# A change to a kernel

A Trainium2 kernel in raw Bass. Each change is traced through the code before it is run; then its result is given, and at the end why.

## The inputs

From the reference program:

~~~python
D_MODEL = 1024
BATCH = 1
SEQ = 1024
DEPTH = 1
DA_HEADS = 4
DA_HEAD_DIM = 64
DA_V_DIM = 2 * DA_HEAD_DIM
DA_QK_WIDTH = DA_HEADS * 2 * DA_HEAD_DIM
DA_WIDTH = DA_HEADS * DA_V_DIM
Q_BLOCK = 128
HB_HEADS = 4
HB_HEAD_DIM = 64
HB_WIDTH = HB_HEADS * HB_HEAD_DIM
MAX_NEG_LOGIT = 80.0
GC_HEADS = 4
GC_KEY_DIM = 32
GC_VAL_DIM = 64
GC_KEY_WIDTH = GC_HEADS * GC_KEY_DIM
GC_WIDTH = GC_HEADS * GC_VAL_DIM
GC_GATE_RANK = 16
GC_GATE_NORMALIZER = 16.0
CHUNK = 64
N_BRANCH = 3
D_FF = 4 * D_MODEL
N_MOD = 6
EPS = 1e-6
IN_SIZES = (DA_QK_WIDTH, DA_QK_WIDTH, DA_WIDTH,
            HB_WIDTH, HB_WIDTH, HB_WIDTH, HB_WIDTH, HB_WIDTH,
            GC_KEY_WIDTH, GC_KEY_WIDTH, GC_WIDTH, GC_WIDTH,
            GC_GATE_RANK, GC_GATE_RANK,
            N_BRANCH * D_MODEL)
D_IN = (2 * DA_QK_WIDTH + DA_WIDTH + 5 * HB_WIDTH + 2 * GC_KEY_WIDTH + 2 * GC_WIDTH
        + 2 * GC_GATE_RANK + N_BRANCH * D_MODEL)
DEPTH_2 = 2
HEAD_DIM = 64
ROPE_THETA = 500000.0
GRID_W = 64
def setup_inputs(seed=0):
    out = dict(first_inputs(seed))
    for name, value in second_inputs(seed + 1).items():
        if name != "x":
            out[name + "_2"] = value
    return out
def setup_inputs(seed=0):
    import zlib
    import numpy as np
    out = dict(_drawn_inputs(seed))
    spreads = {}
    factors = {'diff_subln_g': 4.325,
     'hgrn_norm_g': 4.165,
     'gla_gate_b': 4.848,
     'gla_norm_g': 4.706,
     'norm_mix_2': 2.85,
     'even_gmlp_norm_2': 4.384,
     'even_b_spatial_2': 4.292,
     'odd_cq_norm_2': 8.0,
     'odd_ckv_norm_2': 8.0,
     'odd_dq_norm_2': 8.0,
     'odd_dk_norm_2': 8.0,
     'final_norm_2': 2.837}
    for name, (base, spread) in spreads.items():
        noise = np.random.default_rng([zlib.crc32(name.encode()), seed]).standard_normal(out[name].shape)
        drawn = base * np.exp(spread * noise) if base else spread * noise
        out[name] = __import__('jax').numpy.asarray(drawn.astype(out[name].dtype))
    for name, factor in factors.items():
        out[name] = (out[name] * factor).astype(out[name].dtype)
    return out
~~~

## The kernel

This version passes the check below. Parts that the changes do not touch are left out, as marked.

~~~python
import concourse.bass as bass
from concourse import mybir
from concourse.alu_op_type import AluOpType as ALU
from contextlib import ExitStack
import numpy as np
F32 = mybir.dt.float32
F32R = mybir.dt.float32r
U32 = mybir.dt.uint32
U8 = mybir.dt.uint8
ACT = mybir.ActivationFunctionType
AX = mybir.AxisListType
P = 128
S = 1024
D = 1024
NT = S // P
KD = D // P
HALF = 512
EPS = 1e-6
# ... lines 19 to 24 stand in the diff
    def __enter__(self):
        return self
    def __exit__(self, *exc):
        self.ctx.__exit__(*exc)
        self.nc.clear_and_free_semaphores(self.sems)
        self.nc.all_engine_barrier()
    def sb(self, name, shape, dt=F32):
        return self.ctx.enter_context(self.nc.sbuf_tensor(f"{self.name}_{name}", shape, dt))
    def ps(self, name, shape):
        return self.ctx.enter_context(self.nc.psum_tensor(f"{self.name}_{name}", shape, F32))
    def sem(self, name):
        self.sems.append(self.nc.alloc_semaphore(f"{self.name}_{name}"))
        return self.sems[-1]
    def block(self):
        return self.ctx.enter_context(self.nc.Block())
class Steps:
    def __init__(self, eng, sem):
        self.eng, self.sem, self.n, self.base = eng, sem, 0, 0
# ... lines 43 to 48 left out
    def turned(self, turns):
        assert self.n - self.start == self.per, (self.n - self.start, self.per)
        self.n, self.base = self.start + self.per * turns, 0
class Ring:
    def __init__(self, nc, ctx, w_all):
        self.w, self.total = w_all, w_all.shape[0]
        self.buf, self.buf_r = twin_buffer(nc, ctx, "ring", [P, RING, SLOT])
        self.ready = [ctx.enter_context(nc.semaphore(f"slot_ready{j}")) for j in range(RING)]
# ... lines 57 to 63 left out
        first, self.used = self.used, self.used + count
        return first
    def slot(self, g, k, n):
        return self.buf[:, g % RING, 0:k * n].rearrange("p (k n) -> p k n", k=k)
    def wait(self, eng, g, i=0, per=0):
        assert per % RING == 0
        eng.wait_ge(self.ready[g % RING], i * (per // RING * 16) + 16 * (g // RING + 1))
# ... lines 71 to 74 left out
        def load(g, row, freed):
            if freed is not None:
                sp.wait_ge(self.free, freed)
            sp.dma_start(self.buf[:, g % RING, :], self.w[row, :, :]).then_inc(self.ready[g % RING], 16)
# ... lines 79 to 91 left out
def twin_buffer(nc, ctx, name, shape):
    with nc.sbuf_tensor(f"{name}_r", shape, F32R) as reduced:
        pass
    return ctx.enter_context(nc.sbuf_tensor(name, shape, F32)), reduced
def split(step, dve, x, high, low):
    step(dve.tensor_copy(high, x))
    return dve.tensor_tensor(low, x, high.bitcast(F32), ALU.subtract)
def three_passes(pe, out, left, right, start, stop):
    (lh, ll), (rh, rl) = left, right
    pe.matmul(out, lh, rh, start=start, stop=False)
    pe.matmul(out, lh, rl, start=False, stop=False)
    return pe.matmul(out, ll, rh, start=False, stop=stop)
# ... lines 104 to 106 left out
        first = m["ring"].take(NCH)
# ... lines 108 to 113 left out
        ss, rs = st.sb("ss", [P, NT]), st.sb("rs", [P, NT])
# ... lines 115 to 120 left out
        x_in = [st.sem(f"x_in{t}") for t in range(NT)]
# ... lines 122 to 124 left out
        shift, scale = flat[:, 0:D], flat[:, D:2 * D]
        def slot(c):
            return m["ring"].slot(first + c, KD, HALF)
# ... lines 128 to 219 left out
def norm_stage(nc, m, name, src, gain, out=None):
    with Stage(nc, name) as st:
        turned, K2 = out is None, KD // 2
        x, g, junk = st.sb("x", [P, NT, D]), st.sb("gain", [P, D]), st.sb("junk", [P, D])
        ss, rs = st.sb("ss", [P, NT]), st.sb("rs", [P, NT])
        TP = st.ps("tp", [P, 2, KD, P])
        gain_in, squared, mean_in, root, h_ready, turned_up, act_took, dve_took, stored, stepped = (
            st.sem(s) for s in ("gain_in", "squared", "mean_in", "root", "h_ready", "turned_up", "act_took", "dve_took",
                                "stored", "stepped"))
        x_in = [st.sem(f"x_in{t}") for t in range(NT)]
# ... lines 230 to 272 left out
                    dve.tensor_copy(m["hT"][:, K2:KD, (t - 3) * P:(t - 2) * P], TP[:, (t - 3) % 2, K2:KD, :])\
# ... lines 274 to 292 left out
def group_squares(step, dve, x, tmp, ss):
    step(dve.tensor_tensor(tmp, x, x, ALU.mult))
    step(dve.tensor_reduce(ss, tmp, AX.X, ALU.add))
def rope(step, dve, x1, x2, cos, sin, tmp):
    a, b, c, d = tmp
    dve.tensor_tensor(a, x1, cos, ALU.mult)
    dve.tensor_tensor(b, x2, sin, ALU.mult)
    dve.tensor_tensor(c, x1, sin, ALU.mult)
    step(dve.tensor_tensor(d, x2, cos, ALU.mult))
    dve.tensor_tensor(x1, a, b, ALU.subtract)
    step(dve.tensor_tensor(x2, c, d, ALU.add))
class Attention:
    def __init__(self, st, units, maps, scale, bias=None):
        self.units, self.maps, self.scale, self.bias = units, maps, scale, bias
        self.n_sc = 2 * maps
        self.S = st.ps("scores", [P, 4, HALF])
        self.TP = st.ps("turned", [P, NT, P])
# ... lines 310 to 386 left out
    def dve(self, dve, i, step, out, bias=None, minus_lam=None):
        U, M = self.units, self.maps
        for u in range(-1, U + 1):
# ... lines 390 to 413 left out
            if u >= 1:
# ... lines 415 to 417 left out
                src = self.O[:, w % 2, 0:dst.shape[-1]]
# ... lines 419 to 426 left out
def turn_over(pe, psum, src, ident, done, free, tiles=range(KD)):
    for t in range(NT):
# ... lines 429 to 432 left out
        ins.then_inc(done, 1)
def take_turned(act, psum, dst, done, free, tiles=range(KD)):
    ks = slice(tiles[0], tiles[-1] + 1)
# ... lines 436 to 487 stand in the diff
        @block.gpsimd
        def _(pool):
# ... lines 490 to 504 left out
        def _(pe):
            pe.wait_ge(m["ident_in"], 16)
# ... lines 507 to 521 stand in the diff
                if n >= 1:
                    i = n - 1
                    pe.wait_ge(x_ready, i + 1)
                    if i >= 2:
                        pe.wait_ge(y_in, i - 1)
                    for j in range(NB):
# ... lines 528 to 535 stand in the diff
                        act.wait_ge(xt_done, n - 2)
# ... lines 537 to 545 stand in the diff
                    if i >= 2:
                        act.wait_ge(y_stored[i % 2], 16 * (i // 2))
                    act.activation(y[:, i % 2, :, :], TP[:, i % 2, 0:NB * P].rearrange("p (j n) -> p j n", n=P),
                                   ACT.Copy).then_inc(y_in, 1)
        @block.vector
# ... lines 551 to 565 stand in the diff
                if t == 1 and s_ + 1 < NS:
# ... lines 567 to 593 stand in the diff
        QR, KR, RO = 256, 128, 32
        LOW, WIDE, NB, HEADS, VW = QR + KR + RO, 3 * P + 64, 3, 6, 64
        N = 2 * NT
        first = m["ring"].take(1)
        slots = [(first + j) % RING for j in range(RING)]
        buf, buf_r = m["ring"].buf, m["ring"].buf_r
        widths = (LOW, WIDE, WIDE)
        low = buf[:, slots[3], 0:NT * LOW].rearrange("p (t c) -> p t c", c=LOW)
        h_high = st.sb("h_high", [P, KD, S], F32R)
        h_low = m["hT_r"]
        w_high = st.sb("w_high", [P, 2, KD * WIDE], F32R)
# ... lines 605 to 608 left out
        A, TP, CT = st.ps("acc", [P, 4, HALF]), st.ps("tp", [P, 2, HALF]), st.ps("ct", [P, 2, HALF])
        (par_in, h_cast, h_split, w_cast, w_split, low_done, low_in, low_ready, ct_done, ct_in, ct_used, done, x_in,
         x_ready, xt_done, y_in, root_in, root, lroot_in, lroot, stepped) = (
            st.sem(s_) for s_ in ("par_in", "h_cast", "h_split", "w_cast", "w_split", "low_done", "low_in", "low_ready",
                                  "ct_done", "ct_in", "ct_used", "done", "x_in", "x_ready", "xt_done", "y_in",
                                  "root_in", "root", "lroot_in", "lroot", "stepped"))
        w_in = [st.sem(f"w_in{s_}") for s_ in range(2)]
        v_stored = [st.sem(f"v_stored{b}") for b in range(3)]
        y_stored = [st.sem(f"y_stored{b}") for b in range(2)]
        trig = [st.sb(f"t{j}", [P, NT * 16]) for j in range(4)]
        gq, gk = st.sb("gq", [P, 64]), st.sb("gk", [P, 64])
        gcq, gckv = st.sb("gcq", [P, QR]), st.sb("gckv", [P, KR])
        cos, sin = st.sb("cos", [P, NT * 16]), st.sb("sin", [P, NT * 16])
        params = list(zip(trig, (m["cos_row"], m["sin_row"], m["cos_col"], m["sin_col"])))
        params += [(gq, m["odd_dq_norm_2"]), (gk, m["odd_dk_norm_2"]), (gcq, m["odd_cq_norm_2"]),
                   (gckv, m["odd_ckv_norm_2"]), (cos, m["cos_mla"]), (sin, m["sin_mla"])]
        tmp = st.sb("tmp", [P, 4, P])
        ss, ssl = st.sb("ss", [P, 2, HEADS]), st.sb("ssl", [P, 2, NT])
# ... lines 627 to 706 left out
            def cast_h(q):
                toks = slice(q * 2 * P, (q + 1) * 2 * P)
                act.activation(h_high[:, :, toks], m["hT"][:, :, toks], ACT.Copy).then_inc(h_cast, 1)
# ... lines 710 to 752 left out
            def low_h(q):
                toks = slice(q * 2 * P, (q + 1) * 2 * P)
                dve.wait_ge(h_cast, q + 1)
                dve.tensor_tensor(h_low[:, :, toks], m["hT"][:, :, toks], h_high[:, :, toks].bitcast(F32), ALU.subtract)\
                   .then_inc(h_split, 1)
# ... lines 758 to 818 left out
        w, w_low = twin_buffer(nc, st.ctx, "mla_w", [P, 8, WH])
        w_high = st.sb("w_high", [P, 8, WH], F32R)
# ... lines 821 to 824 left out
        cos, sin = st.sb("cos", [P, NT * 16]), st.sb("sin", [P, NT * 16])
        tmp = st.sb("tmp", [P, 4, G * 16])
        A, TP = st.ps("acc", [P, 4, HALF]), st.ps("tp", [P, 2, 2 * G, P])
        w_in, par_in, w_cast, w_split, done, x_in, x_ready, xt_done, y_in, stepped = (
            st.sem(s_) for s_ in ("w_in", "par_in", "w_cast", "w_split", "done", "x_in", "x_ready", "xt_done", "y_in",
                                  "stepped"))
# ... lines 831 to 921 left out
        even, mla = kind == "even", kind == "mla"
        PAIRS, K0 = {"even": (6, 0), "mla": (4, 0), "gqa": (4, 4)}[kind]
        N = PAIRS * NT
        scale = 96.0 ** -0.5 if mla else 0.125
# ... lines 926 to 940 left out
        TP = st.ps("turned", [P, 2, 4, P])
# ... lines 942 to 948 left out
        LOADS = 1 if even else 2
# ... lines 950 to 1125 left out
                    dve.tensor_tensor(m["hT"][:, K0 + p, o:o + 2 * P], OR[:, g % 2, 0:2 * P], rsb[:], ALU.mult)\
# ... lines 1127 to 1130 left out
        buf, buf_r = m["ring"].buf, m["ring"].buf_r
        w_high = st.sb("w_high", [P, 2, SLOT], F32R)
# ... lines 1133 to 1137 left out
        turned, o_cast, o_split, w_cast, w_split, u_done, u_free, sig_done, summed, stepped = (
            st.sem(x) for x in ("turned", "o_cast", "o_split", "w_cast", "w_split", "u_done", "u_free", "sig_done",
                                "summed", "stepped"))
# ... lines 1141 to 1240 left out
        NS, N, KEEP = 5, 3 * NT, 3
        buf, buf_r = m["ring"].buf, m["ring"].buf_r
        h_high = buf_r[:, 2:4, :].rearrange("p a n -> p (a n)").rearrange("p (k s) -> p k s", k=KD)
        more, more_r = twin_buffer(nc, st.ctx, "diff_gemm_more", [P, 2, SLOT])
        raw = [t_[:, b, :] for t_ in (buf, more) for b in range(2)]
        low = [t_[:, b, :] for t_ in (buf_r, more_r) for b in range(2)]
        h_low = m["hT_r"]
        w_high = st.sb("w_high", [P, 2, SLOT], F32R)
        x = st.sb("x", [P, KEEP, HALF])
        A = st.ps("acc", [P, 4, HALF])
        w_cast, w_split, done, x_in = (st.sem(s_) for s_ in ("w_cast", "w_split", "done", "x_in"))
        w_in = [st.sem(f"w_in{b}") for b in range(RING)]
        stored = [st.sem(f"stored{b}") for b in range(KEEP)]
        LAST = [NT + 4 * s_ for s_ in range(NS)]
        WIDE = [HALF] + [2 * P] * 4
# ... lines 1256 to 1335 left out
def diff_stage(nc, m):
    with Stage(nc, "diff") as st:
# ... lines 1338 to 1348 left out
        lam, lprod, ss = st.sb("lam", [P, 4]), st.sb("lprod", [P, 2, 64]), st.sb("ss", [P, NT * H])
        SA = st.ps("scores", [P, 4, HALF])
        TP = st.ps("turned", [P, 2, 4, P])
        O = st.ps("outs", [P, 2, HALF])
        (par_in, v_in, high, low, scored, shifted, exped, mixed, t_done, ev, pv_done, normed, root_in, root, stepped) = (
            st.sem(x) for x in ("par_in", "v_in", "high", "low", "scored", "shifted", "exped", "mixed", "t_done", "ev",
                                "pv_done", "normed", "root_in", "root", "stepped"))
# ... lines 1356 to 1360 left out
            def load(h):
                if h >= 2:
                    sp.wait_ge(scored, 2 * NT * (h - 1))
                sp.dma_start(qk[:, h % 2, :, :], m["qkT"][2 * h:2 * h + 2, :, :].rearrange("a p n -> p a n"))\
                  .then_inc(qk_in[h % 2], 16)
                if h >= 2:
                    sp.wait_ge(shifted, 2 * NT * (h - 1))
                sp.dma_start(table[:, h % 2, :], m["alibi"][h, :, :]).then_inc(table_in[h % 2], 16)
# ... lines 1369 to 1447 left out
        def _(dve):
# ... lines 1449 to 1496 left out
                    dve.tensor_scalar(m["oN"][:, w % NT, (w // NT) * P:(w // NT + 1) * P], O[:, w % 2, 0:P],
                                      ri[:, c:c + 1], None, ALU.mult).then_inc(normed, 1)
            dve.wait_ge(normed, N)
            dve.wait_ge(pv_done, N)
            sq = sc[:, :, :].rearrange("p a n -> p (a n)").rearrange("p (t g c) -> p t g c", g=H, c=P)
            o = m["oN"][:, :, 0:H * P].rearrange("p t (g c) -> p t g c", c=P)
            s2 = ss[:, :].rearrange("p (t g) -> p t g", g=H)
            group_squares(step, dve, o, sq, s2)
            dve.tensor_scalar(ss[:], ss[:], 1.0 / P, EPS, ALU.mult, ALU.add).then_inc(root_in, 1)
            step(dve.tensor_scalar(g_sub[:], g_sub[:], 1.0 - LAM_INIT, None, ALU.mult))
            dve.wait_ge(root, 2)
# ... lines 1508 to 1514 stand in the diff
        KEEP, mod = 3, scale is not None
        buf, buf_r = m["ring"].buf, m["ring"].buf_r
        slots = [(first + half) % RING for half in range(2)]
        w_high = st.sb("w_high", [P, 2, SLOT], F32R)
        o_high, o_low = st.sb("o_high", [P, 2, KD, P], F32R), m["hT_r"]
        x, h = st.sb("x", [P, KEEP, D]), st.sb("h", [P, 2, D])
        g = st.sb("gain", [P, D])
        sc, sh, gt = h[:, 1, :], st.sb("shift", [P, D]), st.sb("gate", [P, D])
        ss, rs = st.sb("ss", [P, NT]), st.sb("rs", [P, NT])
        TP, Y, TH = st.ps("tp", [P, 2, KD, P]), st.ps("y_ps", [P, 2, HALF]), st.ps("th", [P, KD, P])
        (par_in, o_turned, o_cast, o_split, w_cast, w_split, done, y_free, added, squared, mean_in, root, h_ready,
# ... lines 1526 to 1531 stand in the diff
        n_par = 16 * (1 + 2 * mod + (gate is not None))
        kt = slice(turned[0], turned[-1] + 1) if turned else None
        ks = slice(0, KD - len(turned)) if len(turned) < KD else None
        block = st.block()
        def toks(t):
            return slice(t * P, (t + 1) * P)
# ... lines 1538 to 1540 left out
        def _(sp):
            def load(t):
                if t >= KEEP:
                    sp.wait_ge(stored[t % KEEP], 16 * (t // KEEP))
                    sp.wait_ge(h_ready, t - KEEP + 1)
                sp.dma_start(x[:, t % KEEP, :], src[t * P:(t + 1) * P, :]).then_inc(x_in[t % KEEP], 16)
# ... lines 1547 to 1609 left out
        def _(act):
# ... lines 1611 to 1620 left out
            for half in range(2):
                m["ring"].wait(act, first + half)
                for j in range(2):
                    act.activation(piece(w_high, half, half, j), piece(buf, half, slots[half], j), ACT.Copy)\
                       .then_inc(w_cast, 1)
            for t in range(NT + 2):
                if t + 1 < NT:
# ... lines 1628 to 1634 stand in the diff
                    act.activation(h[:, i % 2, :], x[:, i % KEEP, :], ACT.Square, accum_out=ss[:, i:i + 1]).then_inc(squared, 1)
                    act.wait_ge(mean_in, i + 1)
                    act.activation(rs[:, i:i + 1], ss[:, i:i + 1], ACT.Sqrt).then_inc(root, 1)
        @block.vector
        def _(dve):
# ... lines 1640 to 1670 left out
            for half in range(2):
                for j in range(2):
                    dve.wait_ge(w_cast, 2 * half + j + 1)
                    dve.tensor_tensor(piece(buf_r, half, slots[half], j), piece(buf, half, slots[half], j),
                                      piece(w_high, half, half, j).bitcast(F32), ALU.subtract).then_inc(w_split, 1)
# ... lines 1676 to 1681 stand in the diff
                    add(i, 1)
                    dve.wait_ge(squared, i + 1)
                    dve.tensor_scalar(ss[:, i:i + 1], ss[:, i:i + 1], 1.0 / D, EPS, ALU.mult, ALU.add).then_inc(mean_in, 1)
# ... lines 1685 to 1689 left out
                        step(ins)
                        ins = dve.tensor_tensor(h[:, i % 2, :], h[:, i % 2, :], sh[:], ALU.add)
# ... lines 1692 to 1699 stand in the diff
def mlp_ahead(m):
    def first_loads(sp):
# ... lines 1702 to 1707 stand in the diff
        buf, buf_r = m["ring"].buf, m["ring"].buf_r
        x = st.sb("x", [P, NT, D])
        gt = st.sb("gt", [P, D])
        y = st.sb("y", [P, 2, HALF])
        r = st.sb("relu", [P, 2, HALF])
        w_first, w_high = twin_buffer(nc, st.ctx, "mlp_w_high", [P, 2, SLOT])
        lent = w_first[:, 0, :].rearrange("p (a d) -> p a d", d=D)
# ... lines 1715 to 1732 stand in the diff
        def _(sp):
            sp.dma_start(x[:], m["x1"].rearrange("(t p) d -> p t d", p=P)).then_inc(x_in, 16)
            sp.dma_start(gt[:], m["mod"][0:1, 5 * D:6 * D].to_broadcast([P, D])).then_inc(x_in, 16)
# ... lines 1736 to 1745 left out
        def _(pool):
            for t in range(NT):
                pool.wait_ge(x1_ready, t + 1)
                pool.dma_start(m["x1"][t * P:(t + 1) * P, :], x[:, t, :]).then_inc(stored, 16)
# ... lines 1750 to 1756 stand in the diff
                    f, th = n // 2, n % 2
# ... lines 1758 to 1763 stand in the diff
                    ins.then_inc(z_done, 1)
                pe.wait_ge(w_split, i * 2 + 2)
            def output(i, n, half, t):
                if n >= 4:
                    pe.wait_ge(y_free, i * NY + (n - 3))
                for k in range(F):
# ... lines 1770 to 1773 left out
                    toks, cols = slice(t * P, (t + 1) * P), slice(half * HALF, (half + 1) * HALF)
# ... lines 1775 to 1791 left out
            for t in range(NT):
                for half in range(2):
                    output(TURNS - 1, 2 * t + half, half, t)
                if t >= 2:
# ... lines 1796 to 1803 stand in the diff
                    act.wait_ge(r_free, i * NZ + (n + 1))
                    act.activation(r[:, n % 2, :], Z[:, n % 4, :], ACT.Relu).then_inc(z_free, 1)
            def squares(t, which):
# ... lines 1807 to 1813 left out
                act.activation(junk, x[:, t, :], ACT.Square, accum_out=ss[:, which, t:t + 1]).then_inc(squared, 1)
            def take_root(t, which):
# ... lines 1816 to 1821 stand in the diff
                    take_root(t - 1, 1)
                if t < NT:
# ... lines 1824 to 1842 stand in the diff
                    f, th = n // 2, n % 2
                    dve.wait_ge(z_free, i * NZ + (n + 1))
                    toks = slice(th * HALF, (th + 1) * HALF)
# ... lines 1846 to 1858 left out
            def mean(t, which):
                of = (slice(None), which, slice(t, t + 1))
                dve.wait_ge(squared, 2 * t + which + 1)
                dve.tensor_scalar(ss[of], ss[of], 1.0 / D, EPS, ALU.mult, ALU.add).then_inc(mean_in, 1)
            def inverse(t, which):
                of = (slice(None), which, slice(t, t + 1))
                dve.wait_ge(root, 2 * t + which + 1)
                step(dve.reciprocal(rs[of], rs[of]))
            with dve.Fori(0, TURNS - 1) as i:
                step.turn(i, 2 * NZ + 2)
                hidden(i)
                for n in range(NY):
                    add(i, n, n // NT, n % NT)
                    if n == NT - 1:
                        dve.wait_ge(m["mlp_w_in"][0], i * 16 + 32)
                        split(step, dve, buf[:, 0, :], w_high[:, 0, :], buf_r[:, 0, :]).then_inc(w_split, 1)
# ... lines 1875 to 1887 stand in the diff
                    dve.scalar_tensor_tensor(h[:, t % 2, :], x[:, t - 2, :], rs[:, 1, t - 2:t - 1], g_even,
                                             ALU.mult, ALU.mult).then_inc(h_ready, 1)
                if 1 <= t <= NT:
                    inverse(t - 1, 0)
                    dve.scalar_tensor_tensor(x[:, t - 1, :], x[:, t - 1, :], rs[:, 0, t - 1:t], g_final,
                                             ALU.mult, ALU.mult).then_inc(x1_ready, 1)
                if t < NT:
# ... lines 1895 to 1929 stand in the diff
                if g >= 2:
                    pe.wait_ge(gated, g - 1)
                v = z[:, :, W2 + g * C:W2 + (g + 1) * C]
                pe.matmul(M[:, g % 2, :].rearrange("p (t c) -> p t c", c=C), ws[:, g * P:(g + 1) * P], v,
# ... lines 1934 to 1939 stand in the diff
            m["ring"].release(act)
            act.wait_ge(root_in, 1)
            act.activation(ss[:, :, :], ss[:, :, :], ACT.Sqrt).then_inc(root, 1)
# ... lines 1943 to 1948 stand in the diff
            group_squares(step, dve, v, sq[:, :, :].rearrange("p t (g c) -> p t g c", c=C), ss[:, :, :])
            dve.tensor_scalar(ss[:, :, :], ss[:, :, :], 1.0 / C, EPS, ALU.mult, ALU.add).then_inc(root_in, 1)
# ... lines 1951 to 1958 left out
                dve.scalar_tensor_tensor(m["oN"][:, :, 768 + g * C:768 + (g + 1) * C],
                                         M[:, g % 2, :].rearrange("p (t c) -> p t c", c=C), bs[:, g:g + 1], u,
                                         ALU.add, ALU.mult).then_inc(gated, 1)
def scans_stage(nc, m):
    MAX_NEG_LOGIT = 80.0
    with Stage(nc, "scans") as st:
        NC, LEVELS, KEEP = S // P, 8, 3
        HEADS, DK, VW = (4, 2, 2), (32, 64, 64), (256, 128, 128)
        OFF, GOFF = (768, 512, 640), (0, 256, 384)
        LEV0, NTU = (0, 32, 48, 64), 6
        first = m["ring"].take(2)
        buf, buf_r, ready = m["ring"].buf, m["ring"].buf_r, m["ring"].ready
        h_high = buf_r[:, 2:4, :].rearrange("p a n -> p (a n)").rearrange("p (k s) -> p k s", k=KD)
        h_low = m["hT_r"]
        T = st.sb("T", [P, 2, 3, S])
# ... lines 1974 to 1978 left out
        E = st.sb("E", [P, 2, S])
        KQ, KQ_r = twin_buffer(nc, st.ctx, "scans_KQ", [P, 2, S])
        AT = m["oN"][:, :, 0:4 * P]
        dec = st.sb("dec", [P, 2, NC])
        ss = st.sb("ss", [P, NT, 4])
# ... lines 1984 to 1990 left out
        A, B, G = st.ps("A", [P, 4, HALF]), st.ps("B", [P, 2, HALF]), st.ps("G", [P, 2, HALF])
        B8 = B[:, :, :].rearrange("p a n -> p (a n)").rearrange("p (c v) -> p c v", v=P)
        def quarter(ps):
            return ps.rearrange("p a n -> p (a n)").rearrange("p (c v) -> p c v", v=256)
# ... lines 1995 to 2004 left out
        w_in = [st.sem(f"w_in{b}") for b in range(2)]
        stored = [st.sem(f"stored{b}") for b in range(KEEP)]
        block = st.block()
        params = [(E[:, 0, :], m["levels"]), (E[:, 1, :], m["restart"]), (own[0][:], m["own32"]),
                  (own[1][:], m["own64"]), (gn[0][:], m["gla_norm_g"]), (gn[1][:], m["hgrn_norm_g"]),
                  (lbx[:], m["lb_logits"]), (w2[:], m["gate_w2"]), (b2[:], m["gate_b"])]
# ... lines 2011 to 2014 left out
        STAGED = [("gla", 0, 0, t) for t in range(NT)] + [tile for tile in TILES if tile[0] != "T"]
# ... lines 2016 to 2263 left out
            def cast_h(q):
                toks = slice(q * 2 * P, (q + 1) * 2 * P)
                act.activation(h_high[:, :, toks], m["hT"][:, :, toks], ACT.Copy).then_inc(h_cast, 1)
# ... lines 2267 to 2357 left out
            def low_h(q):
                toks = slice(q * 2 * P, (q + 1) * 2 * P)
                dve.wait_ge(h_cast, q + 1)
                dve.tensor_tensor(h_low[:, :, toks], m["hT"][:, :, toks], h_high[:, :, toks].bitcast(F32), ALU.subtract)\
                   .then_inc(h_split, 1)
# ... lines 2363 to 2832 left out
def build_program(nc, m, out):
    with ExitStack() as ctx:
        m["mod"] = nc.dram_tensor("mod_rows", (1, 6 * D), F32, kind="Internal").ap()
        m["x1"] = nc.dram_tensor("x_rows", (S, D), F32, kind="Internal").ap()
# ... lines 2837 to 2839 left out
        m["gates"] = nc.dram_tensor("branch_gates", (3 * KD, P, S), F32, kind="Internal").ap()
        m["h"] = nc.dram_tensor("h_rows", (S, D), F32, kind="Internal").ap()
        m["ring"] = Ring(nc, ctx, m["w_all"])
        m["hT"], m["hT_r"] = twin_buffer(nc, ctx, "hT", [P, KD, S])
        m["oN"], m["oN_r"] = twin_buffer(nc, ctx, "oN", [P, NT, D])
# ... lines 2845 to 2850 stand in the diff
        mod_norm_stage(nc, m)
        scans_stage(nc, m)
        m["ring"].skip(8)
        m["ring"].limit = BEFORE_MLP
        diff_gemm_stage(nc, m)
# ... lines 2856 to 2866 stand in the diff
        moe_stage(nc, m, 0)
        norm_stage(nc, m, "norm_odd", m["x1"], m["norm_mix_2_1"])
# ... lines 2869 to 2881 left out
def weight_slots(a):
# ... lines 2883 to 2888 left out
    w_in = a["w_in"][0]
# ... lines 2890 to 3007 left out
~~~

## The check

Each version is built for the chip and then run in the instruction-level simulator with its race detector on. The run must end, and the outputs must be finite and agree with the reference within bounds. A version can fail by a data race, a semaphore race, a deadlock, NaN or inf, wrong values, a read of memory that it has not written, or a refusal by the build. The simulator fills memory that was never written with NaN and refuses most reads of bytes that still belong to an earlier tile.

## Change 1, to the kernel above

~~~diff
--- before.py
+++ after.py
@@ -19,6 +19,7 @@
 SLOT = KD * HALF
 RING = 4
 LOWEST = -3.0e38
+EVEN_W = KD * 3 * P
 class Stage:
     def __init__(self, nc, name):
         self.nc, self.name, self.ctx, self.sems = nc, name, ExitStack(), []
@@ -436,52 +437,37 @@
     for t in range(NT):
         act.wait_ge(done, t + 1)
         act.activation(dst[:, ks, t * P:(t + 1) * P], psum[:, t % 2, ks, :], ACT.Copy).then_inc(free, 1)
-def gemm_stage(nc, m, kind):
-    with Stage(nc, f"{kind}_gemm") as st:
-        even = kind == "even"
-        NS, WIDE, NB = (6, 3 * P, 2) if even else (2, 3 * P + 64, 3)
+def gemm_stage(nc, m):
+    with Stage(nc, "even_gemm") as st:
+        NS, WIDE, NB = 6, 3 * P, 2
         N, SIZE, HEADS = NS * NT, KD * WIDE, 2 * NB
         VW = WIDE - NB * P
-        buf, buf_r = (t_[:, :, 0:SIZE] for t_ in (m["ring"].buf, m["ring"].buf_r))
-        h_high = st.sb("h_high", [P, KD, S], F32R)
-        h_low = m["hT_r"]
+        more, more_r = twin_buffer(nc, st.ctx, "even_more", [P, 2, SIZE])
+        w_raw, w_low = ([t_[:, b, 0:SIZE] for b in (1, 0)] + [u_[:, b, :] for b in range(2)]
+                        for t_, u_ in ((m["ring"].buf, more), (m["ring"].buf_r, more_r)))
+        h_high, h_low = ring_halves(m), m["hT_r"]
         w_high = st.sb("w_high", [P, 2, SIZE], F32R)
-        x = m["oN"][:, 0:3, 0:HALF] if even else m["oN"][:, 0:3, HALF:D]
+        x = m["oN"][:, 0:3, 0:HALF]
         y = st.sb("y", [P, 2, NB, P])
         A, TP = st.ps("acc", [P, 4, HALF]), st.ps("tp", [P, 2, HALF])
-        (par_in, h_split, w_split, done, x_in, x_ready, xt_done, y_in, root_in, root, stepped) = (
-            st.sem(s_) for s_ in ("par_in", "h_split", "w_split", "done", "x_in", "x_ready", "xt_done", "y_in",
-                                  "root_in", "root", "stepped"))
-        w_in = [st.sem(f"w_in{b}") for b in range(RING)]
+        (par_in, w_cast, first_split, w_split, done, x_in, x_ready, xt_done, y_in, stepped) = (
+            st.sem(s_) for s_ in ("par_in", "w_cast", "first_split", "w_split", "done", "x_in", "x_ready", "xt_done", "y_in",
+                                  "stepped"))
+        w_in = [m["even_in"]] + [st.sem(f"w_in{b}") for b in range(1, RING)]
         v_stored = [st.sem(f"v_stored{b}") for b in range(3)]
         y_stored = [st.sem(f"y_stored{b}") for b in range(2)]
-        if even:
-            cos, sin = st.sb("cos", [P, NT * 8]), st.sb("sin", [P, NT * 8])
-            params = [(cos, m["cos_even"]), (sin, m["sin_even"])]
-            tmp = st.sb("tmp", [P, 4, 32])
-        else:
-            trig = [st.sb(f"t{j}", [P, NT * 16]) for j in range(4)]
-            gq, gk = st.sb("gq", [P, 64]), st.sb("gk", [P, 64])
-            params = list(zip(trig, (m["cos_row"], m["sin_row"], m["cos_col"], m["sin_col"])))
-            params += [(gq, m["odd_dq_norm_2"]), (gk, m["odd_dk_norm_2"])]
-            tmp = st.sb("tmp", [P, 4, 96])
-            ss = st.sb("ss", [P, 2, HEADS])
-        LOADS = 1 if even else 3
+        cos, sin = st.sb("cos", [P, NT * 8]), st.sb("sin", [P, NT * 8])
+        params = [(cos, m["cos_even"]), (sin, m["sin_even"])]
+        tmp = st.sb("tmp", [P, 4, 32])
         block = st.block()
         @block.sync
         def _(sp):
             def load(s_):
-                w = buf[:, s_ % RING, :].rearrange("p (k n) -> p k n", k=KD)
-                if even:
-                    sp.dma_start(buf[:, s_ % RING, :], m["w_even"][s_, :, :]).then_inc(w_in[s_ % RING], 16)
-                else:
-                    for to, g, of in ((slice(0, P), 2 * s_, slice(0, P)), (slice(P, 2 * P), 2 * s_ + 1, slice(0, P)),
-                                      (slice(2 * P, WIDE), 2 * s_, slice(P, WIDE - P))):
-                        sp.dma_start(w[:, :, to], m["w_gqa"][g, :, :].rearrange("p (k n) -> p k n", k=KD)[:, :, of])                          .then_inc(w_in[s_ % RING], 16)
-            load(0)
+                sp.dma_start(w_raw[s_ % RING], m["w_even"][s_, :, :]).then_inc(w_in[s_ % RING], 16)
+            load(1)
             for t_, src in params:
                 sp.dma_start(t_[:], src).then_inc(par_in, 16)
-            for s_ in range(1, NS):
+            for s_ in range(2, NS):
                 if s_ >= RING:
                     sp.wait_ge(done, (s_ - RING + 1) * NT)
                 load(s_)
@@ -507,15 +493,15 @@
             for n in range(N + 1):
                 if n < N:
                     s_, t = divmod(n, NT)
-                    if t == 0:
-                        pe.wait_ge(w_split, s_ + 1)
-                    if s_ == 0 and t % 2 == 0:
-                        pe.wait_ge(h_split, t // 2 + 1)
+                    if t == 0 and s_:
+                        pe.wait_ge(w_split, s_)
                     if n >= 4:
                         pe.wait_ge(x_in, n - 3)
-                    w = [v.rearrange("p (k n) -> p k n", k=KD) for v in (w_high[:, s_ % 2, :], buf_r[:, s_ % RING, :])]
+                    w = [v.rearrange("p (k n) -> p k n", k=KD) for v in (w_high[:, s_ % 2, :], w_low[s_ % RING])]
                     toks = slice(t * P, (t + 1) * P)
                     for k in range(KD):
+                        if n == 0 and k % 4 == 0:
+                            pe.wait_ge(first_split, k // 4 + 1)
                         ins = three_passes(pe, A[:, n % 4, 0:WIDE], [h[:, k, toks] for h in (h_high, h_low)],
                                            [v[:, k, :] for v in w], k == 0, k == KD - 1)
                     ins.then_inc(done, 1)
@@ -528,8 +514,13 @@
                         ins = pe.transpose(TP[:, i % 2, j * P:(j + 1) * P], x[:, i % 3, j * P:(j + 1) * P],
                                            m["ident"][:])
                     ins.then_inc(xt_done, 1)
+        def half(t_, j):
+            return t_[:, j * SIZE // 2:(j + 1) * SIZE // 2]
         @block.scalar
         def _(act):
+            act.wait_ge(w_in[0], 16)
+            for j in range(2):
+                act.activation(half(w_high[:, 0, :], j), half(w_raw[0], j), ACT.Copy).then_inc(w_cast, 1)
             for n in range(N + 1):
                 if n < N:
                     if n >= 3:
@@ -537,9 +528,6 @@
                         act.wait_ge(v_stored[n % 3], 16 * (n // 3))
                     act.wait_ge(done, n + 1)
                     act.activation(x[:, n % 3, 0:WIDE], A[:, n % 4, 0:WIDE], ACT.Copy).then_inc(x_in, 1)
-                    if not even:
-                        act.wait_ge(root_in, n + 1)
-                        act.activation(ss[:, n % 2, :], ss[:, n % 2, :], ACT.Sqrt).then_inc(root, 1)
                 if n >= 1:
                     i = n - 1
                     act.wait_ge(xt_done, i + 1)
@@ -551,15 +539,14 @@
         def _(dve):
             step = Steps(dve, stepped)
             def split_w(s_):
-                dve.wait_ge(w_in[s_ % RING], 16 * LOADS * (s_ // RING + 1))
+                dve.wait_ge(w_in[s_ % RING], 16 * (s_ // RING + 1))
                 if s_ >= 2:
                     dve.wait_ge(done, (s_ - 1) * NT)
-                split(step, dve, buf[:, s_ % RING, :], w_high[:, s_ % 2, :], buf_r[:, s_ % RING, :]).then_inc(w_split, 1)
-            for q in range(4):
-                toks = slice(q * 2 * P, (q + 1) * 2 * P)
-                split(step, dve, m["hT"][:, :, toks], h_high[:, :, toks], h_low[:, :, toks]).then_inc(h_split, 1)
-                if q == 0:
-                    split_w(0)
+                split(step, dve, w_raw[s_ % RING], w_high[:, s_ % 2, :], w_low[s_ % RING]).then_inc(w_split, 1)
+            for j in range(2):
+                dve.wait_ge(w_cast, j + 1)
+                dve.tensor_tensor(half(w_low[0], j), half(w_raw[0], j), half(w_high[:, 0, :], j).bitcast(F32), ALU.subtract)\
+                   .then_inc(first_split, 1)
             dve.wait_ge(par_in, 16 * len(params))
             for n in range(N):
                 s_, t = divmod(n, NT)
@@ -567,27 +554,9 @@
                     split_w(s_ + 1)
                 dve.wait_ge(x_in, n + 1)
                 v = x[:, n % 3, 0:NB * P].rearrange("p (g c) -> p g c", c=64)
-                if even:
-                    c4, s4 = (u[:, t * 8:(t + 1) * 8].unsqueeze(1).to_broadcast([P, HEADS, 8]) for u in (cos, sin))
-                    tm = [tmp[:, j, :].rearrange("p (g c) -> p g c", g=HEADS) for j in range(4)]
-                    rope(step, dve, v[:, :, 0:8], v[:, :, 8:16], c4, s4, tm)
-                else:
-                    sq = tmp[:, :, :].rearrange("p a n -> p (a n)").rearrange("p (g c) -> p g c", c=64)
-                    s2 = ss[:, n % 2, :]
-                    group_squares(step, dve, v, sq, s2)
-                    dve.tensor_scalar(s2, s2, 1.0 / 64, EPS, ALU.mult, ALU.add).then_inc(root_in, 1)
-                    dve.wait_ge(root, n + 1)
-                    step(dve.reciprocal(s2, s2))
-                    step(dve.tensor_tensor(v, v, s2.unsqueeze(2).to_broadcast([P, HEADS, 64]), ALU.mult))
-                    for of, g in ((slice(0, 4), gq), (slice(4, 6), gk)):
-                        k_ = of.stop - of.start
-                        step(dve.tensor_tensor(v[:, of, :], v[:, of, :], g[:, :].unsqueeze(1).to_broadcast([P, k_, 64]),
-                                               ALU.mult))
-                    for a in range(2):
-                        c4, s4 = (u[:, t * 16:(t + 1) * 16].unsqueeze(1).to_broadcast([P, HEADS, 16])
-                                  for u in trig[2 * a:2 * a + 2])
-                        tm = [tmp[:, j, :].rearrange("p (g c) -> p g c", c=16) for j in range(4)]
-                        rope(step, dve, v[:, :, 32 * a:32 * a + 16], v[:, :, 32 * a + 16:32 * a + 32], c4, s4, tm)
+                c4, s4 = (u[:, t * 8:(t + 1) * 8].unsqueeze(1).to_broadcast([P, HEADS, 8]) for u in (cos, sin))
+                tm = [tmp[:, j, :].rearrange("p (g c) -> p g c", g=HEADS) for j in range(4)]
+                rope(step, dve, v[:, :, 0:8], v[:, :, 8:16], c4, s4, tm)
                 dve.nop().then_inc(x_ready, 1)
 def odd_gemm_stage(nc, m):
     with Stage(nc, "odd_gemm") as st:
@@ -1508,7 +1477,8 @@
             step(dve.reciprocal(ss[:], ss[:]))
             step(dve.tensor_tensor(sq, o, s2.unsqueeze(3).to_broadcast([P, NT, H, P]), ALU.mult))
             step(dve.tensor_tensor(o, sq, g_sub[:, :].unsqueeze(1).unsqueeze(1).to_broadcast([P, NT, H, P]), ALU.mult))
-def out_norm_stage(nc, m, name, src, gain, gate=None, scale=None, shift=None, turned=range(KD), keep=None, ahead=None, o_turned_in=None):
+def out_norm_stage(nc, m, name, src, gain, gate=None, scale=None, shift=None, turned=range(KD), keep=None, ahead=None, o_turned_in=None,
+                   halves=False):
     with Stage(nc, name) as st:
         first = m["ring"].take(2)
         o_turned_in = m["hT"] if o_turned_in is None else o_turned_in
@@ -1526,6 +1496,7 @@
          h_turned, h_taken, stepped) = (
             st.sem(s) for s in ("par_in", "o_turned", "o_cast", "o_split", "w_cast", "w_split", "done", "y_free",
                                 "added", "squared", "mean_in", "root", "h_ready", "h_turned", "h_taken", "stepped"))
+        h_cast = st.sem("h_cast")
         x_in = [st.sem(f"x_in{b}") for b in range(KEEP)]
         stored = [st.sem(f"stored{b}") for b in range(KEEP)]
         kept = [st.sem(f"kept{b}") for b in range(2)]
@@ -1628,7 +1599,11 @@
                     take_o(t + 1)
                 if t >= 2:
                     act.wait_ge(h_turned, t - 1)
-                    act.activation(m["hT"][:, :, toks(t - 2)], TH[:, :, :], ACT.Copy).then_inc(h_taken, 1)
+                    if halves:
+                        act.wait_ge(o_split, t - 1)
+                        act.activation(m["oN_r"][:, :, toks(t - 2)], TH[:, :, :], ACT.Copy).then_inc(h_cast, 1)
+                    else:
+                        act.activation(m["hT"][:, :, toks(t - 2)], TH[:, :, :], ACT.Copy).then_inc(h_taken, 1)
                 if 1 <= t <= NT:
                     i = t - 1
                     act.wait_ge(added, 2 * i + 2)
@@ -1676,6 +1651,10 @@
             dve.wait_ge(par_in, n_par)
             if mod:
                 step(dve.scalar_tensor_tensor(g[:], sc, 1.0, g[:], ALU.add, ALU.mult))
+            def low_h(i):
+                dve.wait_ge(h_cast, i + 1)
+                dve.tensor_tensor(m["hT_r"][:, :, toks(i)], TH[:, :, :], m["oN"][:, :, toks(i)], ALU.subtract)\
+                   .then_inc(h_taken, 1)
             for t in range(NT + 1):
                 if t >= 1:
                     i = t - 1
@@ -1692,8 +1671,12 @@
                     ins.then_inc(h_ready, 1)
                 if t + 1 < NT:
                     low_o(t + 1)
+                if halves and t >= 2:
+                    low_h(t - 2)
                 if t < NT:
                     add(t, 0)
+            if halves:
+                low_h(NT - 1)
 def mlp_load(m, sp, what, turn):
     sp.dma_start(m["ring"].buf[:, what, :], m["w_mlp"][turn, :, :].rearrange("o p n -> (o p) n"))\
       .then_inc(m["mlp_w_in"][what], 16)
@@ -1702,6 +1685,8 @@
         for what in range(2):
             mlp_load(m, sp, what, bass.ds(what, 1))
     return first_loads
+def ring_halves(m):
+    return m["ring"].buf_r[:, 2:4, :].rearrange("p a n -> p (a n)").rearrange("p (k s) -> p k s", k=KD)
 def mlp_stage(nc, m):
     with Stage(nc, "mlp") as st:
         TURNS, F = 8, 4
@@ -1715,18 +1700,19 @@
         g_final, g_even, h = lent[:, 0, :], lent[:, 1, :], lent[:, 2:4, :]
         junk = r[:, :, :].rearrange("p a n -> p (a n)")
         ss, rs = st.sb("ss", [P, 2, NT]), st.sb("rs", [P, 2, NT])
-        h_high = buf_r[:, 2:4, :].rearrange("p a n -> p (a n)").rearrange("p (k s) -> p k s", k=KD)
-        h_low = m["hT_r"]
-        u_high, u_low = m["oN_r"][:, 0:F, :], m["oN_r"][:, F:2 * F, :]
+        h_high, h_low = m["oN_r"], m["hT_r"]
+        next_high = ring_halves(m)
+        u_high, u_low = next_high[:, 0:F, :], next_high[:, F:2 * F, :]
         w1 = [t.rearrange("p (k n) -> p k n", k=KD) for t in (w_high[:, 0, :], buf_r[:, 0, :])]
         w2 = [t.rearrange("p (k n) -> p k n", k=F) for t in (w_high[:, 1, :], buf_r[:, 1, :])]
         Z, Y = st.ps("z", [P, 4, HALF]), st.ps("y_ps", [P, 4, HALF])
         TH = Z[:, :, :].rearrange("p (b a) n -> p b (a n)", b=2).rearrange("p b (k n) -> p b k n", n=P)
-        x_in, h_split, w_split, z_done, z_free, r_free, u_in, y_done, y_free, stepped, added, stored = (
-            st.sem(s) for s in ("x_in", "h_split", "w_split", "z_done", "z_free", "r_free", "u_in", "y_done",
+        x_in, w_cast, first_split, w_split, z_done, z_free, r_free, u_in, y_done, y_free, stepped, added, stored = (
+            st.sem(s) for s in ("x_in", "w_cast", "first_split", "w_split", "z_done", "z_free", "r_free", "u_in", "y_done",
                                 "y_free", "stepped", "added", "stored"))
-        gains_in, squared, mean_in, root, x1_ready, h_ready, h_turned, h_taken = (
-            st.sem(s) for s in ("gains_in", "squared", "mean_in", "root", "x1_ready", "h_ready", "h_turned", "h_taken"))
+        gains_in, squared, mean_in, root, x1_ready, h_ready, h_turned, h_cast, h_taken = (
+            st.sem(s) for s in ("gains_in", "squared", "mean_in", "root", "x1_ready", "h_ready", "h_turned", "h_cast",
+                                "h_taken"))
         block = st.block()
         NZ, NY = 2 * F, 2 * NT
         @block.sync
@@ -1750,7 +1736,6 @@
             pool.wait_ge(stored, 16 * NT)
         @block.tensor
         def _(pe):
-            pe.wait_ge(h_split, 1)
             def hidden(i):
                 pe.wait_ge(w_split, i * 2 + 1)
                 for n in range(NZ):
@@ -1758,6 +1743,8 @@
                     if n >= 4:
                         pe.wait_ge(z_free, i * NZ + (n - 3))
                     for k in range(KD):
+                        if n == 0 and k % 2 == 0:
+                            pe.wait_ge(first_split, k // 2 + 1)
                         cols, toks = slice(f * P, (f + 1) * P), slice(th * HALF, (th + 1) * HALF)
                         ins = three_passes(pe, Z[:, n % 4, :], [w[:, k, cols] for w in w1],
                                            [h_[:, k, toks] for h_ in (h_high, h_low)], k == 0, k == KD - 1)
@@ -1796,8 +1783,13 @@
                     turn_h(t - 2)
             turn_h(NT - 2)
             turn_h(NT - 1)
+        def quarter(t_, j):
+            return t_[:, 0, j * SLOT // 4:(j + 1) * SLOT // 4]
         @block.scalar
         def _(act):
+            act.wait_ge(m["mlp_w_in"][0], 16)
+            for j in range(4):
+                act.activation(quarter(w_high, j), quarter(buf, j), ACT.Copy).then_inc(w_cast, 1)
             with act.Fori(0, TURNS) as i:
                 for n in range(NZ):
                     act.wait_ge(z_done, i * NZ + (n + 1))
@@ -1816,6 +1808,9 @@
                 of = (slice(None), which, slice(t, t + 1))
                 act.wait_ge(mean_in, 2 * t + which + 1)
                 act.activation(rs[of], ss[of], ACT.Sqrt).then_inc(root, 1)
+            def cast_h(t):
+                act.wait_ge(h_turned, t + 1)
+                act.activation(next_high[:, :, t * P:(t + 1) * P], TH[:, t % 2, :, :], ACT.Copy).then_inc(h_cast, 1)
             act.wait_ge(u_in, TURNS * NZ)
             for t in range(NT + 1):
                 if t >= 1:
@@ -1824,19 +1819,19 @@
                     squares(t, 0)
                     take_root(t, 0)
                 if t >= 2:
-                    act.wait_ge(h_turned, t - 1)
-                    act.activation(m["hT"][:, :, (t - 2) * P:(t - 1) * P], TH[:, t % 2, :, :], ACT.Copy).then_inc(h_taken, 1)
+                    cast_h(t - 2)
                 if t < NT:
                     squares(t, 1)
-            act.wait_ge(h_turned, NT)
-            act.activation(m["hT"][:, :, (NT - 1) * P:NT * P], TH[:, (NT - 1) % 2, :, :], ACT.Copy).then_inc(h_taken, 1)
+            cast_h(NT - 1)
         @block.vector
         def _(dve):
             step = Steps(dve, stepped)
             start(dve, r_free)
-            split(step, dve, m["hT"][:, :, :], h_high, h_low[:, :, :]).then_inc(h_split, 1)
-            dve.wait_ge(m["mlp_w_in"][0], 16)
-            split(step, dve, buf[:, 0, :], w_high[:, 0, :], buf_r[:, 0, :]).then_inc(w_split, 1)
+            dve.nop().then_inc(w_split, 1)
+            for j in range(4):
+                dve.wait_ge(w_cast, j + 1)
+                dve.tensor_tensor(quarter(buf_r, j), quarter(buf, j), quarter(w_high, j).bitcast(F32), ALU.subtract)\
+                   .then_inc(first_split, 1)
             dve.wait_ge(x_in, 32)
             def hidden(i):
                 for n in range(NZ):
@@ -1875,13 +1870,18 @@
                 dve.wait_ge(added, i * NY + NY)
             step.turned(TURNS - 1)
             hidden(TURNS - 1)
+            def low_h(t):
+                toks = slice(t * P, (t + 1) * P)
+                dve.wait_ge(h_cast, t + 1)
+                dve.tensor_tensor(h_low[:, :, toks], TH[:, t % 2, :, :], next_high[:, :, toks].bitcast(F32), ALU.subtract)\
+                   .then_inc(h_taken, 1)
             dve.wait_ge(gains_in, 32)
-            for t in range(NT + 2):
+            for t in range(NT + 3):
                 if t < NT:
                     add(TURNS - 1, 2 * t, 0, t)
                 if 1 <= t <= NT:
                     mean(t - 1, 0)
-                if t >= 2:
+                if 2 <= t < NT + 2:
                     inverse(t - 2, 1)
                     if t >= 4:
                         dve.wait_ge(h_turned, t - 3)
@@ -1895,35 +1895,46 @@
                     add(TURNS - 1, 2 * t + 1, 1, t)
                 if 1 <= t <= NT:
                     mean(t - 1, 1)
+                if t >= 3:
+                    low_h(t - 3)
 def spatial_stage(nc, m):
     with Stage(nc, "spatial") as st:
         G, C, W2 = 4, 64, 256
         first = m["ring"].take(1)
+        buf, buf_r = m["ring"].buf, m["ring"].buf_r
+        slot = first % RING
+        assert slot == 0
+        h_high, h_low = ring_halves(m), m["hT_r"]
+        w_high = st.sb("w_high", [P, SLOT], F32R)
         z = st.sb("z", [P, NT, HALF])
         sq = st.sb("sq", [P, NT, W2])
         ss = st.sb("ss", [P, NT, G])
         gn, ws, bs = st.sb("gn", [P, W2]), st.sb("ws", [P, G * P]), st.sb("bs", [P, G])
         Z = st.ps("z_ps", [P, 4, HALF])
         M = st.ps("mixed", [P, 2, HALF])
-        par_in, z_done, z_free, root_in, root, v_ready, mixed, gated, stepped = (
-            st.sem(s) for s in ("par_in", "z_done", "z_free", "root_in", "root", "v_ready", "mixed", "gated",
+        par_in, w_cast, w_split, z_done, z_free, root_in, root, v_ready, mixed, gated, stepped = (
+            st.sem(s) for s in ("par_in", "w_cast", "w_split", "z_done", "z_free", "root_in", "root", "v_ready", "mixed", "gated",
                                 "stepped"))
         block = st.block()
         @block.sync
         def _(sp):
             for t, src in ((gn, m["even_gmlp_norm_2"]), (ws, m["w_spatial"]), (bs, m["b_spatial"])):
                 sp.dma_start(t[:], src).then_inc(par_in, 16)
+            sp.dma_start(buf[:, 1, 0:EVEN_W], m["w_even"][0, :, :]).then_inc(m["even_in"], 16)
             m["ring"].feed(sp)
+        def quarter(t_, j):
+            return t_[:, j * SLOT // 4:(j + 1) * SLOT // 4]
         @block.tensor
         def _(pe):
-            w = m["ring"].slot(first, KD, HALF)
-            m["ring"].wait(pe, first)
+            w = [t_.rearrange("p (k n) -> p k n", k=KD) for t_ in (w_high[:, :], buf_r[:, slot, :])]
             for t in range(NT):
                 if t >= 4:
                     pe.wait_ge(z_free, t - 3)
                 for k in range(KD):
-                    ins = pe.matmul(Z[:, t % 4, :], m["hT"][:, k, t * P:(t + 1) * P], w[:, k, :],
-                                    start=k == 0, stop=k == KD - 1)
+                    if t == 0 and k % 2 == 0:
+                        pe.wait_ge(w_split, k // 2 + 1)
+                    ins = three_passes(pe, Z[:, t % 4, :], [h[:, k, t * P:(t + 1) * P] for h in (h_high, h_low)],
+                                       [v[:, k, :] for v in w], k == 0, k == KD - 1)
                 ins.then_inc(z_done, 1)
             pe.wait_ge(v_ready, 1)
             for g in range(G):
@@ -1934,6 +1945,9 @@
                           start=True, stop=True).then_inc(mixed, 1)
         @block.scalar
         def _(act):
+            m["ring"].wait(act, first)
+            for j in range(4):
+                act.activation(quarter(w_high, j), quarter(buf[:, slot, :], j), ACT.Copy).then_inc(w_cast, 1)
             for t in range(NT):
                 act.wait_ge(z_done, t + 1)
                 act.activation(z[:, t, :], Z[:, t % 4, :], ACT.Gelu_apprx_tanh).then_inc(z_free, 1)
@@ -1943,6 +1957,10 @@
         @block.vector
         def _(dve):
             step = Steps(dve, stepped)
+            for j in range(4):
+                dve.wait_ge(w_cast, j + 1)
+                dve.tensor_tensor(quarter(buf_r[:, slot, :], j), quarter(buf[:, slot, :], j),
+                                  quarter(w_high, j).bitcast(F32), ALU.subtract).then_inc(w_split, 1)
             dve.wait_ge(par_in, 48)
             dve.wait_ge(z_free, NT)
             v = z[:, :, W2:2 * W2].rearrange("p t (g c) -> p t g c", c=C)
@@ -2845,6 +2863,7 @@
         m["ident_dram"], m["ident"] = m["ident"], ctx.enter_context(nc.sbuf_tensor("identity", [P, P], F32))
         m["ident_in"] = ctx.enter_context(nc.semaphore("ident_in"))
         m["mlp_w_in"] = [ctx.enter_context(nc.semaphore(f"mlp_w_in{j}")) for j in range(2)]
+        m["even_in"] = ctx.enter_context(nc.semaphore("even_in"))
         m["v_in"] = ctx.enter_context(nc.semaphore("v_in"))
         m["up_in"] = [ctx.enter_context(nc.semaphore(f"up_in{j}")) for j in range(2)]
         m["ring"].limit = 12
@@ -2856,11 +2875,11 @@
         diff_stage(nc, m)
         merge_stage(nc, m)
         out_norm_stage(nc, m, "out", m["x"], m["norm_mlp_g"], gate=2, scale=4, shift=3, turned=(), ahead=mlp_ahead(m),
-                       o_turned_in=m["oN"])
+                       o_turned_in=m["oN"], halves=True)
         m["ring"].limit = BEFORE_MLP + 1
         mlp_stage(nc, m)
         spatial_stage(nc, m)
-        gemm_stage(nc, m, "even")
+        gemm_stage(nc, m)
         m["ring"].limit = BEFORE_MLP + 1 + 2 + 48 + 1
         heads_stage(nc, m, "even")
         out_norm_stage(nc, m, "out_even", m["x1"], m["norm_ffn_2_0"], turned=range(6, 8), keep=m["h"])
~~~

### Trace

1. The diff in order.
   - `EVEN_W` = 8·3·128 = 3072.
   - `gemm_stage` keeps only the even case. Raw weights sit in ring slots 1, 0 and `even_more`, and `h_high` in ring slots 2:4. The first weight's split is shared between scalar and vector (`w_cast`, `first_split`), and `w_in[0]` becomes `even_in`.
   - `out_norm_stage(halves=True)` writes `oN_r` and `hT_r` from `TH`, with new `h_cast`; `h_taken` moves to vector.
   - `ring_halves` is new.
   - `mlp_stage` takes `h_high` from `oN_r` and `u` from ring slots 2:4. Its first weight is split in quarters, and its tail writes `next_high` and `hT_r`.
   - `spatial_stage` uses three passes on halves, asserts slot 0, and prefetches the first even weight into slot 1.
   - `build_program` adds `even_in` and changes the calls.

2. Out stage, who still needs `oN`? With `turned=()`, `kt` is None and `ks` is 0:8, so the projection's input is `oN` by token columns. Scalar overwrites `oN_r[:, :, toks(t-2)]` after `h_turned >= t-1` and `o_split >= t-1`. At t=2, tile 0 has been transposed as h, which needed its projection, which needed both cast and low half. The body of `low_o` is left out, but this chain holds whether it signals once or twice per tile. At t=9, tile 7 needs `o_split` 8, and `low_o(7)` is issued at vector t=6. Scalar's own reads for t+1 touch other columns. Closed.

3. Out stage, can moving `h_taken` to vector lock? Scalar turn t does `h_cast` t-1, then `squared` t. Vector turn t waits `squared` t first, so the later `low_h(t-2)`, waiting `h_cast` t-1, is already satisfied. The transpose of tile t-2 needs at most `h_taken` t-2 for the single `TH`, given by `low_h(t-3)` in vector turn t-1, and `h_ready` t-1 from the same turn. The printed `squared` dependence already required that transpose before `add(t, 0)`, so the left-out tensor order cannot put it behind tile t+1. Last: vector t=8 does `low_h(6)` and the trailer `low_h(7)`, with `h_cast` 8 from scalar t=9. Counts are 8 and 8.

4. Out stage, is `TH` or `hT_r` disturbed? Scalar reads `TH`, signals `h_cast` on that instruction, and vector then reads. The two engines are never in the bank together, which the Trainium skill's PSUM page requires. `hT_r` columns i held `o_low`; their projection finished before `h_turned` i+1. `m["oN"]` is the F32 view of the bytes just written through `oN_r`, as `twin_buffer` arranges. Eight tiles fill [P, 8, 1024] of both halves.

5. MLP start. `h_high` = `oN_r` and `h_low` = `hT_r` are complete after the stage barrier. The quarter width is 1024 = two k blocks of 512. The tensor engine at n=0 waits `first_split` 1,2,3,4 at k=0,2,4,6, matching. `w_split` gets 1 from `dve.nop()` and `hidden(0)` waits 1; that nop covers no data, because the data wait is `first_split`. Later turns repeat satisfied `first_split` waits while `w_split >= i*2+1` orders them. Could the next load of slot 0 overtake scalar's read? Any load ordered behind the matmuls is ordered behind `first_split`, hence `w_cast`. The loader's waits themselves are left out.

6. `u` in ring slots 2:4. `ring_halves` is 2·4096 = 8·1024 elements, so `u_high` is rows 0:4 and `u_low` rows 4:8. The early loads use slots 0 and 1 only. Out's weights end at the barrier. Nothing printed in mlp before its tail touches 2:4 otherwise.

7. MLP tail: does `cast_h(t)` destroy `u` still wanted? It writes all eight rows at columns of tile t, which overlap both `u` halves. `output` for tile t reads only those columns as `toks`. `output(…, 2t)` and `2t+1` precede `turn_h(t)` on the tensor engine, called two tiles later, and the Trainium skill's TensorE page says matmuls complete in program order. Thus `h_turned` t+1 covers both outputs of tile t, while tile t+1 columns stay intact. `hT_r` was last read in `hidden(7)`, before any of these outputs.

8. MLP tail waits. Vector turn 3: `low_h(0)` needs `h_cast` 1, from scalar turn 2. Its transpose needs `h_ready` 1 from vector turn 2. The same vector turn has just waited `mean(2, 1)`, i.e. `squares(2, 1)`, issued after `cast_h(0)` on scalar; satisfied. Middle, turn 6: `low_h(3)` needs `cast_h(3)` in scalar turn 5; transpose 3 needs `h_ready` 4 (vector 5) and, for two `TH` buffers, `h_taken` 2 (`low_h(1)`, vector 4). End: transpose 7 needs `h_ready` 8 (vector 9) and `h_taken` 6 (`low_h(5)`, vector 8); `low_h(7)` runs at turn 10. With `2 <= t < NT + 2` turn 10 does nothing else. A wait one tighter, `h_taken` 7, is met by `low_h(6)` in turn 9. No cycle.

9. Spatial. `assert slot == 0` needs `BEFORE_MLP` divisible by four. That constant is not printed. Out takes the two slots before it while `mlp_ahead` fills 0 and 1, which fits slots 2 and 3 for out, so spatial gets 0. `w_high` is [P, 4096] with quarters again two k blocks; `w_split` 1..4 matches. Vector writes low over raw only after scalar's cast of that quarter. Release follows `z_done` NT, after every weight read.

10. Prefetch to slot 1 in spatial. Its last user is mlp's second weight, before the barrier. `limit` is `BEFORE_MLP + 1`, so `feed` adds only slot 0. The increment goes to `even_in`, which the Stage exit does not clear. In gemm, scalar waits 16 on it; `load(4)` raises it to 32 after `done >= 8`, and `split_w(4)` waits 16·2. The earlier wait is ordered before via `w_cast` and `first_split`.

11. Even gemm buffers. s=0 slot 1, s=1 slot 0, s=2,3 `more`, s=4 slot 1, s=5 slot 0. `load(5)` waits `done` 16, after s=1. `h_high` in 2:4 is untouched. Halves are 1536 = four k blocks of 384, and the waits at k=0 and 4 are 1 and 2. `split_w(1)` gives `w_split` 1, wanted at s=1; `split_w(5)` gives 5, wanted at s=5. `split_w(2)` waits `done` 8 before reusing `w_high` half 0. `x` uses `oN` columns 0:512; the spatial result starts at 768.

12. Removed names. `even`, `ss`, `LOADS`, `root` disappear; the printed remains use none, while the storing lines are left out and unchanged. Space: gemm trades 32 KiB of `h_high` for 24 KiB; spatial holds 128 KiB global plus 16+16+8 KiB and small tiles, below the usable 208 KiB. MLP and out add only semaphores. New vector subtracts have at most one PSUM input and start at partition 0.

13. Nothing found fails. The riskiest access is `cast_h(t)` over live `u` bytes, closed by `act.wait_ge(h_turned, t + 1)` and per-tile `toks` in `output`. Residual doubt lies in `BEFORE_MLP` and the left-out waits. The forecast is a pass.

Verdict before the run: it passes the check (chance of passing: 86 in 100).

### Result

The version read memory that it had not written, or went out of bounds.

~~~text
RuntimeError: Attempt to read data for sbuf tensor oN (id: 11) accessed memory that's potentially conflicting with
  - oN_r (line 94, 
~~~

## Trying a fix

The message refuses a read of sbuf tensor `oN` (id 11) because the bytes now belong to `oN_r`; it is cut after "line 94", the `with nc.sbuf_tensor(f"{name}_r", ...)` line of `twin_buffer` in the failing version. The two handles share an address but not ownership. In the out stage with `halves=True`, scalar writes `m["oN_r"][:, :, toks(t - 2)]` from `TH` and raises `h_cast`. The added `low_h(i)` waits for it, then reads the same columns as `m["oN"][:, :, toks(i)]`. The order is right and the handle is wrong. The repair must read through the handle that wrote, viewed as F32, as the other high-half subtractions do with `.bitcast(F32)`. The change's other printed subtractions already do so; writing through `oN` instead would deprive `h_high` in mlp of its F32R owner.

~~~diff
--- before.py
+++ after.py
@@ -1654,5 +1654,6 @@
             def low_h(i):
                 dve.wait_ge(h_cast, i + 1)
-                dve.tensor_tensor(m["hT_r"][:, :, toks(i)], TH[:, :, :], m["oN"][:, :, toks(i)], ALU.subtract)\
+                dve.tensor_tensor(m["hT_r"][:, :, toks(i)], TH[:, :, :], m["oN_r"][:, :, toks(i)].bitcast(F32),
+                                  ALU.subtract)\
                    .then_inc(h_taken, 1)
             for t in range(NT + 1):
~~~

The subtraction now reads the handle that scalar has just written, so the ownership refusal goes, and the F32 view leaves shape and values as intended. No semaphore, count or allocation changes. The run stopped in the out stage, so the new mlp, spatial and even stages may still hide a second fault, most likely in a left-out load wait or in the value of `BEFORE_MLP`. Their printed waits and handles agree, which makes a pass likely. Chance of passing: 88 in 100.

The patched version passed the check.

The run confirms that `low_h` was the refused read and that the rest of the change passes, so the feared second fault did not show; the patched version was not run on a chip. The patch only quiets the check: the same bytes are read as F32 behind the same waits. It gives up no overlap and no part of the change, and the printed code shows no other place to mend.

## Why change 1 failed

The rule is that most reads, this vector operand among them, must go through the handle that last wrote the bytes, even where two handles share an address. It comes from the stated check and the message, and the repaired line bears it out. Before the change scalar copied `TH` into `m["hT"]`, and the MLP stage's `split` read it back under that same name.

Only the checker objects. By the code, both handles are meant to share one range, the wait on `h_cast` orders the pair, and the Trainium skill's SBUF page describes an operand by a start address and steps, not by a tensor name.

The trace in hindsight. Step 4 went wrong. It visited the deciding read and closed it with "`m["oN"]` is the F32 view of the bytes just written through `oN_r`, as `twin_buffer` arranges". That shows equal addresses. It does not show that the checker accepts a read through a handle that did not write the bytes.

The printed code gave the contrast. `twin_buffer` makes two `sbuf_tensor` objects rather than a view. The nearest model was the `low_h` that the same change adds to mlp, which reads `next_high[:, :, toks].bitcast(F32)`.

The order that steps 2 and 3 derive for the out stage holds, and the patched version keeps it. Step 13 ranked `cast_h` over live `u` bytes as the riskiest access, while the changed handle deserved that place.

To carry over. When a change adds a read of a buffer that has two aliased handles, match the handle of the read with the handle of the last write. Equal bytes and a correct wait do not satisfy a checker that tracks ownership by tensor.
